# A change to a kernel

A Trainium2 kernel in raw Bass. Each change is traced through the code before it is run; then its result is given, and at the end why.

## The inputs

From the reference program:

~~~python
D_MODEL = 1024
BATCH = 1
SEQ = 256
DEPTH = 1
CHUNK = 64
Q_BLOCK = 128
EPS = 1e-6
FOX_HEADS = 4
FOX_DIM = 128
GDN_HEADS = 4
GDN_DK = 128
GDN_DV = 128
GDN_CONV = 4
SB_HEADS = 4
SB_DIM = 128
MEM_TOKENS = 256
MEM_HEADS = 4
MEM_DIM = 128
D_FF = 2816
FFN_CONV = 3
N_BRANCH = 3
FOX_W = FOX_HEADS * FOX_DIM
GDN_KW = GDN_HEADS * GDN_DK
GDN_VW = GDN_HEADS * GDN_DV
SB_W = SB_HEADS * SB_DIM
MEM_W = MEM_HEADS * MEM_DIM
IN_SPLITS = (
    FOX_W, FOX_W, FOX_W, FOX_HEADS,
    GDN_KW, GDN_KW, GDN_VW, GDN_HEADS, GDN_HEADS, GDN_VW,
    SB_W, SB_W, SB_W,
    N_BRANCH * D_MODEL,
)
N_IN = sum(IN_SPLITS)
RET_WIDTH = D_MODEL // 2
RET_HEADS = 4
RET_HEAD_DIM = RET_WIDTH // RET_HEADS
CONV_WIDTH = D_MODEL - RET_WIDTH
CONV_GROUPS = 8
CONV_K = 3
MIX_WIDTH = RET_WIDTH + CONV_WIDTH
IN_COLS = 4 * RET_WIDTH + 3 * CONV_WIDTH
CHUNK_2 = 128
ROPE_BASE = 10000.0
N_GROUPS = 8
EXPERTS_PER_GROUP = 8
N_EXPERTS = N_GROUPS * EXPERTS_PER_GROUP
TOP_K = 2
MOE_BLOCK = 128
def setup_inputs(seed=0):
    out = dict(first_inputs(seed))
    for name, value in second_inputs(seed + 1).items():
        if name != "x":
            out[name + "_2"] = value
    return out
def setup_inputs(seed=0):
    import zlib
    import numpy as np
    out = dict(_drawn_inputs(seed))
    spreads = {}
    factors = {'fox_qnorm': 5.192,
     'fox_knorm': 7.632,
     'gdn_onorm': 3.56,
     'gate_bias': 8.0,
     'norm_xq': 8.0,
     'norm_mem': 8.0,
     'mq_norm': 8.0,
     'mk_norm': 8.0,
     'ffn_conv_b': 4.565,
     'ret_gn_w_2': 5.577,
     'norm2_w_2': 3.207,
     'router_g_b_2': 8.0,
     'router_e_b_2': 8.0,
     'final_norm_w_2': 2.845}
    for name, (base, spread) in spreads.items():
        noise = np.random.default_rng([zlib.crc32(name.encode()), seed]).standard_normal(out[name].shape)
        drawn = base * np.exp(spread * noise) if base else spread * noise
        out[name] = __import__('jax').numpy.asarray(drawn.astype(out[name].dtype))
    for name, factor in factors.items():
        out[name] = (out[name] * factor).astype(out[name].dtype)
    return out
~~~

## The kernel

This version passes the check below. Parts that the changes do not touch are left out, as marked.

~~~python
from contextlib import ExitStack
import numpy as np
import concourse.bass as bass
from concourse import mybir
ALU = mybir.AluOpType
ACT = mybir.ActivationFunctionType
F32 = mybir.dt.float32
I32 = mybir.dt.int32
BF16 = mybir.dt.bfloat16
F32R = mybir.dt.float32r
AX = mybir.AxisListType.X
P = 128
T = 256
TT = T // P
D = 1024
DC = D // P
# ... lines 17 to 20 left out
E = 64
CAP = 32
GROUP = 4
NG = E // GROUP
MAXPASS = T // CAP
# ... lines 26 to 29 left out
SLOT = 4096
UNIT = 2048
RAW = 5
HIGH = 3
def columns(*parts):
    at, n = {}, 0
    for name, width in parts:
        at[name] = slice(n, n + width)
        n += width
    return at, n
C1, NC1 = columns(("ident", P), ("ones", 256), ("inv1024", P), ("eps", 1), ("before", P), ("slots", CAP),
                  ("outranks", E), ("steps", MAXPASS - 1),
                  ("inv128", P), ("tri", P), ("fox_mask", 384), ("sb_neg", 384), ("sb_mask", 384), ("chunk_mask", P),
                  ("levels", P * len(LEVELS)), ("sel", H * 256), ("negsel", H * P), ("reset", T))
C1_EARLY = C1["inv128"].start
C2, NC2 = columns(("rot", P), ("cosq", T), ("sinq", T), ("cosk", T), ("sink", T), ("decay", H * 384))
SM, NSM = columns(("norm_mix", DC), ("norm_xq", DC), ("norm_mem", DC), ("norm_ffn", DC), ("norm1", DC),
                  ("norm2", DC), ("final", DC), ("fox_q", 1), ("fox_k", 1), ("gdn_o", 1), ("mq", 1), ("mk", 1),
                  ("ret_gn", H), ("gate_b", 3 * DC), ("gdn_conv", 48), ("ffn_conv", 6 * FC), ("ffn_b", 2 * FC),
                  ("conv2", 12), ("rows", 3))
# ... lines 50 to 54 left out
for _j in range(FC // 2):
    UNITS += [f"U{_c}" for _c in (2 * _j + 2, 2 * _j + 3) if _c < FC] + [f"D{_j}"]
# ... lines 57 to 59 left out
ORDER = {name: n for n, name in enumerate(UNITS)}
def program(nc, c1_in, c2_in, sm_in, rb_in, x_in, mem_in, dense_in, rows_w_in, router_w_in, final_w_in, experts_in, out):
    with ExitStack() as ctx:
        sems = {}
        def sem(name):
            if name not in sems:
                sems[name] = ctx.enter_context(nc.semaphore(name))
            return sems[name]
        WORDS = 57128
        arena_at = -(-nc.sbuf_base // 32) * 32
# ... lines 70 to 76 stand in the diff
            assert at + int(np.prod(shape)) <= WORDS, (name, at, shape)
            t = nc.alloc_sbuf_tensor_at(name, [P, *shape], dtype, offset=arena_at + 4 * at)
            return t[(slice(None),) * (1 + len(shape))]
        def rounded(name, at, *shape):
            return placed(name, at, shape, F32R)
        def carve(stage, at, *parts):
            tensors = {}
            for name, *shape in parts:
                tensors[name] = placed(f"{stage}_{name}", at, shape)
                at += int(np.prod(shape))
            return tensors, at
        A, FREE = carve("a", 0, ("gdn_qk", H, 2, T), ("gdn_v", H, T), ("kd", 2 * H, 2, P), ("k_in", 2 * H, P),
                        ("k_tail", 2 * H, P), ("eg", H, T))
        RING = FREE
        raw = carve("w", RING, ("raw", RAW, UNIT))[0]["raw"]
        w_low = rounded("w_low", RING, RAW, UNIT)
# ... lines 93 to 101 stand in the diff
                      ("sb_q", H, T), ("sb_k", H, T), ("sb_v", TT, 512), ("gz", H, T), ("v_in", 2 * H, P),
                      ("state", H, P), ("s", 2, 384), ("pt", 2, 384), ("vnew", 512), ("rows", 6, T), ("tok", TT, 24), ("st", 32), ("rows_w", DC, ROWS_W))
        A.update(AB)
        A["tmp"] = carve("a", _ - DC * ROWS_W, ("tmp", 512))[0]["tmp"]
        A["h"] = carve("a", LATE, ("h", DC, T))[0]["h"]
# ... lines 107 to 112 left out
        CHUNK_ROWS = tuple(slice(c * CHUNK, (c + 1) * CHUNK) for c in range(2))
        A["gsb"] = half(sq[:, 4:8, :].rearrange("p a b -> p (a b)"), 512)
        A["tmp2"] = carve("a", LATE, ("tmp2", 4, 512))[0]["tmp2"]
        W4 = H * T
        ya = rounded("ya_high", LATE + 2 * W4, H, T), rounded("ya_low", LATE + 3 * W4, H, T)
        yc = rounded("yc_high", LATE + 5 * W4, H, T), rounded("yc_low", LATE + 6 * W4, H, T)
        yb = rounded("yb_high", LATE + 9 * W4, H, T), rounded("yb_low", LATE + 8 * W4, H, T)
        M_G = LATE + 4 * W4
        m_gained = rounded("m_gained_high", M_G, DC, T), rounded("m_gained_low", M_G + DC * T, DC, T)
        warm_zero = placed("warm_zero", M_G + 2 * DC * T, (P,), BF16)
        A["mixed"] = carve("a", 0, ("mixed", DC, T))[0]["mixed"]
        mixed = rounded("mixed_high", 3 * W4, DC, T), rounded("mixed_low", 5 * W4, DC, T)
        M, _ = carve("m", LATE, ("mem", DC, T), ("hm_hi", DC, T), ("hm_lo", DC, T), ("q", H, T), ("k", H, T), ("v", TT, 512),
                     ("s", 2, 512), ("pt", 2, 512), ("st", 32), ("sq", H, T), ("sq_q", H, T))
        mem_raw = placed("mem_raw", LATE + 2 * W4, (DC, T))
        mem_sq = placed("mem_sq", LATE + 5 * W4, (DC, T))
        hm = rounded("hm_high", LATE + 2 * W4, DC, T), rounded("hm_low", LATE + 4 * W4, DC, T)
        ym = rounded("ym_high", LATE + 6 * W4, H, T), rounded("ym_low", LATE + 7 * W4, H, T)
        F, _ = carve("f", LATE + DC * T, ("y", 3, 2, T), ("sa", 3, T), ("act", 2, T), ("act_hi", 4, T), ("act_lo", 4, T),
                     ("ym", 5, T), ("g_hi", DC, T), ("g_lo", DC, T), ("up", 2, 2, T))
        F_G = LATE + 8 * W4
        act_high, act_low = rounded("act_high", F_G - 13 * T, 4, T), rounded("act_low", F_G - 9 * T, 4, T)
        f_gained = rounded("f_gained_high", F_G, DC, T), rounded("f_gained_low", F_G + DC * T, DC, T)
        R, _ = carve("r", LATE, ("cat", DC, T), ("q", H, T), ("k", H, T), ("kraw", H, T), ("v", TT, 512), ("qraw", H, T),
                     ("g", H, T), ("gb", H, T), ("gc", H, T), ("pt", 2, 384))
        R_AT = {nm: LATE + DC * T + n * W4 for n, nm in enumerate(("q", "k", "kraw", "v", "qraw", "g", "gb", "gc", "pt"))}
        R["c2"] = carve("r", 0, ("c2", NC2))[0]["c2"]
        v_sums = carve("r", NC2, ("v_sums", 8))[0]["v_sums"]
        cat = rounded("cat_high", LATE + 2 * W4, DC, T), rounded("cat_low", LATE + 4 * W4, DC, T)
        R_G = LATE + DC * T + 6 * W4
        R_END = -(-_ // 8) * 8
        r_gained = rounded("r_gained_high", R_G, DC, T), rounded("r_gained_low", R_END, DC, T)
        X, X_END = carve("x", LATE, ("lg", TT, 72), ("one_g", TT, 8), ("el", TT, E), ("r", TT, 64),
                     ("gate", TT, E), ("member", TT, E), ("rank", TT, E), ("htok", TT, D), ("s", TT, GROUP * CAP),
                     ("sg", TT, GROUP * P), ("xt", DC, P), ("sil", P), ("act", P), ("actT", P), ("yb", T),
                     ("scat", T), ("count", 80))
        X["zero"] = placed("x_zero", X_END, (P,), BF16)
        X_END += P // 2
        X["router_w"] = carve("x", X_END + 3 * SLOT, ("router_w", DC, 72))[0]["router_w"]
        sq_last = half(X["htok"][:, 0, 0:2 * T])
        tok_w = carve("y", 0, ("w", D))[0]["w"]
        tok_sq = carve("y", H_AT + 2 * DC * T, ("sq", TT, 4, T))[0]["sq"]
        tok_out = carve("y", H_AT, ("out", TT, D))[0]["out"]
        tok_st = X["r"].rearrange("p a b -> p (a b)")
# ... lines 157 to 163 stand in the diff
        ident = C("ident")
        class Banks:
            def __init__(self, name, banks):
# ... lines 167 to 192 left out
                eng.sem_inc(sem(f"{self.name}_empty{self.units[unit] % len(self.banks)}"), 1)
            def emptied(self, ins, unit):
                ins.then_inc(sem(f"{self.name}_empty{self.units[unit] % len(self.banks)}"), 1)
# ... lines 196 to 218 stand in the diff
        def loaded(name):
            n = place(name)
            return sem(f"unit_loaded{n}"), 16 * (1 + len([u for u in UNITS[:ORDER[name]] if place(u) == n]))
        WEIGHT_PIECES = {UNITS[0]: 4, UNITS[1]: 2}
# ... lines 223 to 243 left out
        block = ctx.enter_context(nc.Block())
        @block.tensor
        def _(pe):
# ... lines 247 to 254 left out
            def chunk_of(pair, *at):
                return [v[(slice(None), *at)] for v in pair]
# ... lines 257 to 326 left out
            def unit_in_pieces(name, steps):
                n, at = ORDER[name], DC // WEIGHT_PIECES[name]
                ps = half(proj.fill(pe, name))
                w = [v.rearrange("p (k n) -> p k n", k=DC) for v in (high(name), low(name))]
                for k in range(DC):
                    if k in steps:
                        steps[k]()
                    if k % at == 0:
                        pe.wait_ge(sem("w_low"), pieces(n) - WEIGHT_PIECES[name] + k // at + 1)
# ... lines 336 to 342 left out
            pe.wait_ge(sem("consts_loaded"), 16)
# ... lines 344 to 346 left out
            pe.wait_ge(sem("late_consts_loaded"), 48)
            ps = aux.fill(pe, "rows")
            for k in range(DC):
                last = mm(ps[0:ROWS_W, 0:T], A["rows_w"][:, k, :], A["h"][:, k, :], start=(k == 0), stop=(k == DC - 1))
            aux.filled(last, "rows")
# ... lines 352 to 358 left out
            pe.wait_ge(sem("late_consts_loaded"), 48)
            pe.wait_ge(sem("gdn_rows"), 1)
            for unit_name, rows_of in (("tok", ((0, 64), (1, 64))), ("tok_beta", ((2, 32),))):
                ps = aux.fill(pe, unit_name)
                for t in range(TT):
                    for j, (row, base) in enumerate(rows_of):
                        o = (len(rows_of) * t + j) * H
                        last = mm(ps[:, o:o + H], A["rows"][base:base + H, row, t * P:(t + 1) * P],
                                  ident[base:base + H, base:base + H], start=True, stop=True)
# ... lines 368 to 370 left out
            for t in range(TT):
                last = mm(ps[:, t * H:(t + 1) * H], A["rows"][0:H, 3, t * P:(t + 1) * P], ident[0:H, 0:H],
# ... lines 373 to 628 left out
            down_ps = [half(aux.fill(pe, f"down{b}")) for b in range(4)]
            def down(j):
                w = parts(f"D{j}", 2)
                ends = j == FC // 2 - 1
                steps = [(c, n) for c in range(2) for n in range(DC)]
                for c, n in sorted(steps, key=lambda step: step[1] // 2) if ends else steps:
# ... lines 635 to 639 left out
                    if ends and c == 1 and n % 2:
                        aux.filled(last, f"down{n // 2}")
                    elif not ends and n == DC - 1:
                        last.then_inc(sem("ffn_act_used"), 1)
                done[f"D{j}"] = aux.full("down3") if ends else (sem("ffn_act_used"), 2 * j + 2)
            up(2); up(3)
            up(4); down(0)
            up(5); down(1)
            for c in range(4, FC, 2):
# ... lines 649 to 651 left out
                down(c // 2)
# ... lines 653 to 770 left out
            ps = aux.fill(pe, "count")
            mm(ps[:, 0:E], C("ones", n=P), X["member"][:, 0, :], start=True, stop=False)
            aux.filled(mm(ps[:, 0:E], C("ones", n=P), X["member"][:, 1, :], start=False, stop=True), "count")
# ... lines 774 to 777 left out
                              X["s"][:, t, :], start=(t == 0), stop=(t == TT - 1))
                return last
# ... lines 780 to 798 stand in the diff
                                  expert_gu(j, k)[:, :, s * P:(s + 1) * P], start=(k == 0), stop=(k == DC - 1))
# ... lines 800 to 806 stand in the diff
                    gather_pair(1)
                    aux.wait_empty(pe, "rank")
                else:
                    for c in range(DC):
                        last = gather(c, 4 + c // 4, c % 4)
                        if c == 3:
                            last.then_inc(sem("xt_lo"), 1)
# ... lines 814 to 824 stand in the diff
                        last = nc.tensor.transpose(psum[:, 7, 256 + t * P:256 + (t + 1) * P],
                                                   X["sg"][:, t, j * P:(j + 1) * P], ident)
# ... lines 827 to 843 stand in the diff
                        for s in range(4):
# ... lines 845 to 854 stand in the diff
            last.then_inc(sem("moe_done"), 1)
        @block.scalar
        def _(act):
            chain = [0]
            ac = nc.scalar.activation
            def link(ins):
                chain[0] += 1
                ins.then_inc(sem("act_chain"), 1)
                act.wait_ge(sem("act_chain"), chain[0])
            warmed = [0]
            def warm(function):
                n = warmed[0]
                ac(warm_out[0:1, n:n + 1], c1[0:1, C1["eps"]], function)
# ... lines 868 to 878 left out
            def mean_root(name):
                act.wait_ge(*aux.full(f"ms_{name}"))
                ps = psum[:, aux.banks[aux.units[f"ms_{name}"] % len(aux.banks)], :]
                link(ac(sq[:, 0, :], ps[:, T:2 * T], ACT.Sqrt, scale=1.0 / (32 * D), bias=C("eps")))
# ... lines 883 to 908 left out
            act.dma_start(sm, sm_in).then_inc(sem("small_loaded"), 16)
# ... lines 910 to 913 left out
            def first_high(name, q):
                n = UNIT // WEIGHT_PIECES[name]
# ... lines 916 to 931 left out
            act.wait_ge(sem("consts_loaded"), 16)
# ... lines 933 to 938 left out
            for nm, first in (("gq", 0), ("gk", H), ("gv", 2 * H)):
                for u in range(2):
                    if nm == "gv":
                        ps = half(proj.wait(act, f"{nm}{u}"))
                    else:
                        ahead({"gq": "gv1", "gk": f"gz{u}"}[nm], 0)
                        act.wait_ge(sem("up_scaled"), first // 2 + u + 1)
                        ps = A[f"fox_{nm[1]}"][:, 2 * u:2 * u + 2, :]
                    for i in range(2):
                        ch = first + 2 * u + i
# ... lines 949 to 951 left out
            ps = aux.wait(act, "rows")
            rw = A["rows"]
            ac(rw[0:H, 4, :], ps[0:H, 0:T], ACT.Abs, bias=S_("rows", 0, 0, H))
            ac(rw[64:64 + H, 4, :], ps[64:64 + H, 0:T], ACT.Abs, bias=S_("rows", 2, 64, H))
            link(ac(rw[32:32 + H, 2, :], ps[32:32 + H, 0:T], ACT.Sigmoid))
            ac(rw[0:H, 4, :], rw[0:H, 4, :], ACT.Exp, scale=-1.0)
            ac(A["st"][64:64 + H, 30:31], S_("rows", 1, 64, H), ACT.Exp)
# ... lines 959 to 1036 left out
            def solve_evac(lv, c):
                ps = aux.wait(act, f"x{lv}{c}")
                rows = CHUNK_ROWS[c]
# ... lines 1040 to 1193 left out
            def tap(c):
                if c == 5 or c >= 6 and c % 2 == 0:
                    ahead(f"D{c // 2 - 2}")
# ... lines 1197 to 1217 left out
            ahead(f"D{FC // 2 - 2}")
# ... lines 1219 to 1221 left out
            ahead(f"D{FC // 2 - 1}")
# ... lines 1223 to 1301 left out
            ac(X["count"][:, 20:22], ps[:, 0:2], ACT.Sqrt, bias=C("eps")).then_inc(sem("n2_root"), 1)
            act.wait_ge(sem("n2_factor"), 1)
            def keep_htok(hf):
                for t in range(TT):
                    ps = proj.wait(act, f"htok{t}{hf}")
                    ac(X["htok"][:, t, hf * 512:(hf + 1) * 512], ps, ACT.Copy,
                       scale=X["count"][:, 22 + t:23 + t]).then_inc(sem("htok"), 1)
# ... lines 1309 to 1312 left out
            for t in range(TT):
                last = ac(X["r"][:, t, 8:16], X["lg"][:, t, 0:8], ACT.Exp, bias=X["r"][:, t, 1:2],
                          scale=X["count"][:, 22 + t:23 + t], accum_out=X["r"][:, t, 2:3])
            last.then_inc(sem("router_exp"), 1)
            act.wait_ge(sem("expert_max"), 1)
            for t in range(TT):
                last = ac(X["r"][:, t, 40:48], X["r"][:, t, 32:40], ACT.Exp, bias=X["r"][:, t, 4:5],
                          scale=X["count"][:, 22 + t:23 + t])
# ... lines 1321 to 1331 left out
            def group_pass(i, first=False):
                if not first:
                    act.wait_ge(sem("xt_lo"), i + 2)
                    ac(X["xt"][:, 0:4, :], half(psum[:, 4, :], P), ACT.Copy).then_inc(sem("xt_lo_kept"), 1)
                for j in range(GROUP):
                    q = i * GROUP + (j + 1)
                    act.wait_ge(sem("gate_up"), q + 3)
                    ac(X["sil"], psum[:, GU_BANK[j % 2], 0:P], ACT.Silu).then_inc(sem("e_silu"), 1)
                    act.wait_ge(sem("scatter"), q)
                    ac(X["scat"], psum[:, 7, 256:512], ACT.Copy).then_inc(sem("scatter_kept"), 1)
# ... lines 1342 to 1350 stand in the diff
            for t in range(TT):
                last = ac(tok_sq[:, t, :, :], psum[:, 0:4, t * T:(t + 1) * T], ACT.Square, accum_out=tok_st[:, t:t + 1])
            link(last)
            ac(tok_st[:, 2:4], tok_st[:, 0:2], ACT.Sqrt, scale=1.0 / D, bias=C("eps")).then_inc(sem("root_ready"), 1)
        @block.vector
        def _(dve):
            V = nc.vector
            chain = [0]
            def link(ins):
                chain[0] += 1
                ins.then_inc(sem("dve_chain"), 1)
                dve.wait_ge(sem("dve_chain"), chain[0])
# ... lines 1363 to 1414 left out
            def first_low(name, q):
                n = UNIT // WEIGHT_PIECES[name]
# ... lines 1417 to 1439 left out
            def conv(nm, u):
# ... lines 1441 to 1443 left out
                for s in (1, 2, 3):
                    for i in range(2):
                        ch = 2 * n + i
                        o = conv_dst(ch)[:, s:T]
                        ins = V.scalar_tensor_tensor(o, ps[:, i, 0:T - s], S_("gdn_conv", 4 * ch + 3 - s), o,
                                                     ALU.mult, ALU.add)
# ... lines 1450 to 1467 left out
            dve.wait_ge(sem("late_consts_loaded"), 48)
            ps = aux.wait(dve, "rows")
            dve.wait_ge(sem("rows_ln"), 1)
            rw = A["rows"]
            V.tensor_scalar(rw[0:H, 4, :], ps[0:H, 0:T], S_("rows", 0, 0, H), 0.0, ALU.add, ALU.min)
            link(V.tensor_scalar(rw[64:64 + H, 4, :], ps[64:64 + H, 0:T], S_("rows", 2, 64, H), 0.0, ALU.add, ALU.max))
            V.tensor_tensor(rw[0:H, 4, :], rw[0:H, 4, :], rw[0:H, 5, :], ALU.subtract)
            link(V.tensor_tensor(rw[64:64 + H, 4, :], rw[64:64 + H, 4, :], rw[64:64 + H, 5, :], ALU.add))
            aux.emptied(V.tensor_tensor_scan(rw[0:H, 3, :], C("ones", H), rw[0:H, 4, :], 0.0, ALU.mult, ALU.add), "rows")
            link(V.tensor_scalar(rw[64:64 + H, 4, :], rw[64:64 + H, 4, :], A["st"][64:64 + H, 30:31], -1.0, ALU.mult, ALU.mult))
            dve.sem_inc(sem("fox_c"), 1)
            link(V.tensor_tensor_scan(rw[64:64 + H, 0, :], C("reset", H, base=64), rw[64:64 + H, 4, :], 0.0, ALU.mult, ALU.add))
# ... lines 1480 to 1554 left out
            def solve_sub(lv, c, nm):
                ps = aux.wait(dve, f"{nm}{lv}{c}")
                rows = CHUNK_ROWS[c]
# ... lines 1558 to 1799 left out
            for b in range(4):
                ps = aux.wait(dve, f"down{b}")
# ... lines 1802 to 1865 left out
            def conv_taps(u):
                dve.wait_ge(sem("conv_tap"), u + 1)
                for s in (1, 2):
                    for i in range(2):
                        ch = 2 * u + i
                        o = R["cat"][:, H + ch, s:T]
                        last = V.scalar_tensor_tensor(o, R["gc"][:, ch, 0:T - s], S_("conv2", 3 * ch + 2 - s), o,
                                                      ALU.mult, ALU.add)
# ... lines 1874 to 1910 left out
            for i in range(2):
                ps = proj.wait(dve, f"o211_{i}")
                link(V.tensor_tensor(x[:, 6 + i, :], x[:, 6 + i, :], ps[:, 0:T], ALU.add))
# ... lines 1914 to 1920 left out
            V.reciprocal(X["count"][:, 22:24], X["count"][:, 20:22]).then_inc(sem("n2_factor"), 1)
            dve.wait_ge(sem("late_consts_loaded"), 48)
            for t in range(TT):
                ps = aux.wait(dve, f"router{t}")
                last = V.scalar_tensor_tensor(lg[:, t, :], rb, X["count"][:, 20 + t:21 + t], ps[:, 0:72], ALU.mult, ALU.add)
# ... lines 1926 to 1929 left out
            def ahead_of(out, values):
# ... lines 1931 to 1936 left out
                link(V.tensor_reduce(out, pairs, AX, ALU.add))
# ... lines 1938 to 1943 left out
            link(V.tensor_reduce(r[:, :, 32:40], X["el"].rearrange("p t (g e) -> p t e g", e=8), AX, ALU.add))
# ... lines 1945 to 1952 left out
            factor = X["count"][:, 22:24].rearrange("p (a b) -> p a b", b=1)
# ... lines 1954 to 1957 left out
            def ranked(g0, n):
                return V.scalar_tensor_tensor(X["rank"][:, :, g0:g0 + n], half(ps[:, 0:2 * E], E)[:, :, g0:g0 + n], 2.0 * T,
                                              X["member"][:, :, g0:g0 + n], ALU.add, ALU.mult)
            link(ranked(0, GROUP))
# ... lines 1962 to 1965 left out
            placed_at(X["rank"][:, :, 0:GROUP], GROUP).then_inc(sem("placed"), 1)
            link(ranked(GROUP, E - GROUP))
            aux.release(dve, "rank")
            def places(g0):
                for t in range(TT):
                    rk = X["rank"][:, t, bass.ds(g0, GROUP)]
                    last = V.tensor_tensor(half(X["s"][:, t, :], CAP),
                                           C("slots").rearrange("p (a b) -> p a b", a=1).broadcast_to([P, GROUP, CAP]),
                                           rk.rearrange("p (a b) -> p a b", b=1).broadcast_to([P, GROUP, CAP]),
                                           ALU.is_equal)
                last.then_inc(sem("placed"), 1)
            def gated(g0):
                for t in range(TT):
                    gt = X["gate"][:, t, bass.ds(g0, GROUP)]
                    s = X["s"][:, t, :].rearrange("p (a r c) -> p a r c", a=GROUP, r=1).broadcast_to([P, GROUP, 4, CAP])
                    last = V.tensor_tensor(X["sg"][:, t, :].rearrange("p (a r c) -> p a r c", a=GROUP, r=4), s,
                                           gt.rearrange("p (a r c) -> p a r c", r=1, c=1).broadcast_to([P, GROUP, 4, CAP]),
                                           ALU.mult)
                    rk = X["rank"][:, t, bass.ds(g0, GROUP)]
                    last = V.tensor_scalar(rk, rk, -float(CAP), None, ALU.add)
                last.then_inc(sem("places"), 1)
            ps = aux.wait(dve, "count")
            link(V.tensor_reduce(X["count"][:, 0:1], ps[:, 0:E], AX, ALU.max))
# ... lines 1989 to 1996 stand in the diff
            link(V.tensor_tensor(r[:, :, 7:8], r[:, :, 6:7], r[:, :, 2:3], ALU.mult))
            link(V.reciprocal(r[:, :, 7:8], r[:, :, 7:8]))
# ... lines 1999 to 2002 left out
            def group_pass(i, first=False):
                if not first:
                    dve.wait_ge(sem("xt_hi"), i + 2)
                    V.tensor_copy(X["xt"][:, 4:8, :], half(psum[:, 5, :], P)).then_inc(sem("xt_hi_kept"), 1)
                for j in range(GROUP):
# ... lines 2008 to 2014 stand in the diff
                places(g0)
# ... lines 2016 to 2024 stand in the diff
            inverse_root(tok_st[:, 2:4])
            for t in range(TT):
# ... lines 2027 to 2032 left out
        def _(sp):
            for hf in range(2):
                c = slice(hf * DC // 2, (hf + 1) * DC // 2)
                sp.dma_start(x[:, c, :], x_in[:, c, :]).then_inc(sem(f"x_loaded{hf}"), 16)
                c = slice(hf * UNIT // 2, (hf + 1) * UNIT // 2)
                sp.dma_start(raw[:, place(UNITS[0]), c], dense_in[0][:, c]).then_inc(
                    sem("first_half_loaded") if hf == 0 else loaded(UNITS[0])[0], 16)
# ... lines 2040 to 2063 stand in the diff
                    load_early(2, 2000, 4048)
                if n >= RAW:
                    sp.wait_ge(*done[UNITS[n - RAW]])
# ... lines 2067 to 2073 stand in the diff
                    sp.wait_ge(*added(0)(3))
# ... lines 2075 to 2083 stand in the diff
                    load_early(2, EARLY_GU[2] * 1024, 2 * SLOT)
                sp.dma_start(raw[:, place(name), :], dense_in[n]).then_inc(loaded(name)[0], 16)
                if name == "g21":
                    sp.wait_ge(sem("ret_p"), H)
                    load_early(0, 0, EARLY_GU[0] * 1024)
                if name == "o200":
                    sp.wait_ge(sem("ret_o"), H)
                    load_early(2, 4048, EARLY_GU[2] * 1024)
            def load_slot(u):
                raw_at, high_at = UNIT * place(u) - SLOT, UNIT * (ORDER[u] % HIGH)
                assert 0 <= raw_at <= 2 * SLOT - 2 * UNIT
                g = E_W["gu1"].rearrange("p c g f -> p (c g f)")
                load_part(1, raw_at, UNIT, g[:, raw_at:raw_at + UNIT], "gu_loaded1")
# ... lines 2097 to 2113 stand in the diff
            def load_last_slot(i):
                raw_at, n = UNIT * place("o211") - SLOT + i * UNIT // 2, UNIT // 2
                assert ORDER["o211"] % HIGH == 1
                load_part(1, raw_at, n, E_W["gu1"].rearrange("p c g f -> p (c g f)")[:, raw_at:raw_at + n], "gu_loaded1")
                load_part(1, 2 * SLOT + i * n, n, expert_dn[1][:, i, :], "dn_loaded1")
# ... lines 2119 to 2158 stand in the diff
                o = (slice(None), q // 2, slice(q % 2 * 512, (q % 2 + 1) * 512))
                sp.dma_start(out[o], tok_out[o]).then_inc(sem("stored"), 16)
            sp.wait_ge(sem("stored"), 64)
def constants():
    i = np.arange(P)
    c1 = np.zeros((P, NC1), np.float32)
    def put(c, at, name, v):
        c[:, at[name]] = v
    put(c1, C1, "ident", np.eye(P))
    put(c1, C1, "ones", 1.0)
    put(c1, C1, "inv128", 1.0 / P)
    put(c1, C1, "inv1024", 1.0 / D)
    put(c1, C1, "tri", i[:, None] >= i[None, :])
    put(c1, C1, "before", i[:, None] < i[None, :])
    causal = np.where(i[None, :] <= i[:, None], 0.0, NEG)
    put(c1, C1, "fox_mask", np.concatenate([causal, np.zeros((P, P)), causal], 1))
# ... lines 2175 to 2177 left out
    put(c1, C1, "sb_neg", np.where(ok, -1.0, 0.0))
    put(c1, C1, "sb_mask", np.where(ok, 0.0, NEG))
    same = i[:, None] // CHUNK == i[None, :] // CHUNK
    put(c1, C1, "chunk_mask", np.where(same & (i[None, :] >= i[:, None]), 0.0, NEG))
# ... lines 2182 to 2184 left out
    put(c1, C1, "levels", np.concatenate(lv, 1))
    for hd in range(H):
        c1[i % 32 == hd, C1["sel"].start + hd * 256:C1["sel"].start + (hd + 1) * 256] = 1.0
        c1[i % 32 == hd, C1["negsel"].start + hd * P:C1["negsel"].start + (hd + 1) * P] = -1.0
    put(c1, C1, "slots", 2 * T + np.arange(CAP)[None, :])
    n = np.arange(E)
    put(c1, C1, "outranks", np.where(n % 8 < n // 8, 0.0, np.finfo(np.float32).tiny)[None, :])
    put(c1, C1, "reset", (np.arange(T) % CHUNK != 0)[None, :])
    put(c1, C1, "steps", CAP * np.arange(1, MAXPASS)[None, :])
    put(c1, C1, "eps", EPS)
    c2 = np.zeros((P, NC2), np.float32)
    hf = P // 2
# ... lines 2197 to 2214 left out
    return c1, c2
def kernel(**inputs):
# ... lines 2217 to 2222 left out
    def tile(w):
        return w.reshape(-1, P, w.shape[1]).transpose(1, 0, 2)
    c1, c2 = constants()
    sm = np.zeros((P, NSM), f32)
    def put(name, v):
        sm[:, SM[name]] = v
# ... lines 2229 to 2233 left out
    for name, key in (("gdn_conv", "gdn_conv"), ("ffn_conv", "ffn_conv"), ("conv2", "conv_w_2")):
        w = a[key][0]
        put(name, w.reshape(w.shape[0], -1, P).transpose(2, 1, 0).reshape(P, -1))
    r0 = SM["rows"].start
    sm[0:H, r0] = a["fox_fbias"][0]
    sm[64:64 + H, r0 + 1] = a["gdn_a_log"][0]
    sm[64:64 + H, r0 + 2] = a["gdn_dt_bias"][0]
# ... lines 2241 to 2247 left out
    for j, name in enumerate(("ff", "gb", "ga")):
        rows_w[:, :, 32 * j:32 * j + H] = tile(col[name])
    win2, wo2 = a["w_in_2"][0], a["w_o_2"][0]
    dense = np.empty((len(UNITS), P, UNIT), f32)
    def lay(name, w):
        dense[ORDER[name]] = tile(w).reshape(P, UNIT)
        if name == "o211":
            dense[ORDER[name]] = tile(w).reshape(P, DC, 2, P).transpose(0, 2, 1, 3).reshape(P, UNIT)
    def lay_all(name, w, width):
        for u in range(w.shape[1] // width):
# ... lines 2258 to 2260 left out
    for bn, b in enumerate("abc"):
        for hf in range(2):
            lay_all(f"g{b}{hf}", col["gate"][:, bn * D + hf * 512:bn * D + (hf + 1) * 512], 256)
        lay_all(f"o{b}_", a[f"w_o{b}"][0], 512)
    for hf in range(2):
# ... lines 2266 to 2271 left out
    up, dn = a["w_up"][0], a["w_down"][0]
    for c in range(FC):
        lay(f"U{c}", np.concatenate([up[:, c * P:(c + 1) * P], up[:, (FC + c) * P:(FC + c + 1) * P]], 1))
    for j in range(FC // 2):
        lay(f"D{j}", dn[j * 256:(j + 1) * 256])
    for j, name in enumerate(("q2", "k2", "v2", "g2", "gb2", "gc2", "u2")):
        lay_all(name, win2[:, j * 512:(j + 1) * 512], 256)
    router_w = np.ascontiguousarray(tile(np.concatenate(
        [a["router_g_w_2"][0], a["router_e_w_2"][0].transpose(1, 0, 2).reshape(D, E)], 1)))
    rb = np.ascontiguousarray(np.broadcast_to(
        np.concatenate([a["router_g_b_2"][0], a["router_e_b_2"][0].reshape(-1)])[None, :], (P, 72)))
    final_w = np.ascontiguousarray(np.broadcast_to(a["final_norm_w_2"].reshape(1, D), (P, D)).astype(f32))
    experts = np.empty((E, P, 3 * SLOT), f32)
    ev = experts.reshape(E, P, 3, SLOT)
    gub = np.stack([a["w_gate_2"][0], a["w_up_2"][0]], 2).reshape(E, DC, P, 1024).transpose(0, 2, 1, 3)
    ev[:, :, 0] = gub[:, :, 0:4].reshape(E, P, SLOT)
    ev[:, :, 1] = gub[:, :, 4:8].reshape(E, P, SLOT)
    ev[:, :, 2] = a["w_down_2"][0].reshape(E, 4, P, D).transpose(0, 2, 1, 3).reshape(E, P, SLOT)
# ... lines 2290 to 2294 left out
    for name, v in (("c1", c1), ("c2", c2), ("small", sm), ("router_b", rb), ("x_t", features(a["x"])),
# ... lines 2296 to 2298 left out
        args.append(nc.dram_tensor(name, v.shape, mybir.dt.from_np(v.dtype), kind="ExternalInput").ap())
    args.append(nc.dram_tensor("out_t", (P, TT, D), F32, kind="ExternalOutput").ap())
# ... lines 2301 to 2303 left out
    return np.ascontiguousarray(got.transpose(1, 0, 2).reshape(T, D))[None]
~~~

## The check

Each version is built for the chip and then run in the instruction-level simulator with its race detector on. The run must end, and the outputs must be finite and agree with the reference within bounds. A version can fail by a data race, a semaphore race, a deadlock, NaN or inf, wrong values, a read of memory that it has not written, or a refusal by the build. The simulator fills memory that was never written with NaN and refuses most reads of bytes that still belong to an earlier tile.

## Change 1, to the kernel above

~~~diff
--- before.py
+++ after.py
@@ -70,7 +70,7 @@
         arena = ctx.enter_context(nc.sbuf_tensor("arena", [P, WORDS], F32))
         psum = ctx.enter_context(nc.psum_tensor("psum", [P, 8, 512], F32))
         warm_out = ctx.enter_context(nc.sbuf_tensor("warm_out", [P, 16], F32))
-        n_iter_i = ctx.enter_context(nc.sbuf_tensor("n_iter_i", [P, 1], I32))
+        last_pass_i = ctx.enter_context(nc.sbuf_tensor("last_pass_i", [P, 1], I32))
         def half(v, w=T):
             return v.rearrange("p (a b) -> p a b", b=w)
         def placed(name, at, shape, dtype=F32):
@@ -93,9 +93,10 @@
         w_high = rounded("w_high", RING + RAW * UNIT, HIGH, UNIT)
         RINGS_END = RING + (RAW + HIGH) * UNIT
         assert RINGS_END == 6 * SLOT, RINGS_END
-        B, LATE = carve("all", RINGS_END, ("c1", NC1), ("sm", NSM), ("rb", 72), ("x", DC, T), ("h", DC, T), ("h_lo", DC, T),
+        B, LATE = carve("all", RINGS_END, ("c1", C1_EARLY), ("sm", NSM), ("rb", 72), ("c1_late", NC1 - C1_EARLY),
+                        ("x", DC, T), ("h", DC, T), ("h_lo", DC, T),
                         ("sq", DC, T))
-        c1, sm, rb, x, h, sq = (B[k] for k in ("c1", "sm", "rb", "x", "h", "sq"))
+        c1, c1_late, sm, rb, x, h, sq = (B[k] for k in ("c1", "c1_late", "sm", "rb", "x", "h", "sq"))
         H_AT = LATE - 3 * DC * T
         h_high, h_low = rounded("h_high", H_AT, DC, T), rounded("h_low", H_AT + DC * T, DC, T)
         AB, _ = carve("a", LATE, ("t", 2 * H, P), ("u", 2 * H, P), ("fox_q", H, T), ("fox_k", H, T), ("fox_v", TT, 512),
@@ -157,7 +158,8 @@
         def C(name, rows=P, lo=0, n=None, base=0):
             s = C1[name]
             n = s.stop - s.start if n is None else n
-            return c1[base:base + rows, s.start + lo:s.start + lo + n]
+            at = s.start + lo
+            return c1[base:base + rows, at:at + n] if at < C1_EARLY else c1_late[base:base + rows, at - C1_EARLY:at - C1_EARLY + n]
         def S_(name, i=0, base=0, rows=P):
             c = SM[name].start + i
             return sm[base:base + rows, c:c + 1]
@@ -196,23 +198,26 @@
         proj = Banks("proj", (0, 1, 2, 3))
         aux = Banks("aux", (4, 5, 6, 7))
         GU_BANK = (6, 4)
-        E_W, E_END = carve("e", 0, *((f"{nm}{b}", *shape) for b in range(2)
-                                 for nm, shape in (("gu", (DC, 2, 512)), ("dn", (4, D)))))
-        assert E_END == RINGS_END
-        E_W["gu2"] = carve("e", X_END, ("gu2", DC, 2, 512))[0]["gu2"]
-        E_W["dn2"] = carve("e", H_AT + DC * T, ("dn2", 4, D))[0]["dn2"]
-        E_W["gu3_lo"] = carve("e", RINGS_END + C1_EARLY, ("gu3_lo", DC // 2, 2, 512))[0]["gu3_lo"]
-        E_W["gu3_hi"] = carve("e", H_AT - DC * T, ("gu3_hi", DC // 2, 2, 512))[0]["gu3_hi"]
-        E_W["dn3"] = carve("e", X_END + 2 * SLOT, ("dn3", 4, D))[0]["dn3"]
+        EXPERT = 3 * SLOT
+        EXPERT_AT = (0, EXPERT, X_END, LATE - EXPERT)
+        E_W = {}
+        for j in range(GROUP):
+            whole = carve("e", EXPERT_AT[j], (f"all{j}", EXPERT))[0][f"all{j}"]
+            E_W[f"all{j}"] = whole
+            E_W[f"gu{j}"] = whole[:, 0:2 * SLOT].rearrange("p (c g f) -> p c g f", g=2, f=512)
+            E_W[f"dn{j}"] = whole[:, 2 * SLOT:EXPERT].rearrange("p (c d) -> p c d", d=D)
+        assert 2 * EXPERT == RINGS_END
         expert_dn = [E_W[f"dn{j}"] for j in range(GROUP)]
+        GU_PIECES = (2, 5, 4, 1)
+        DN_PIECES = (2, 3, 1, 1)
+        SECOND_PIECES = (5, 2, 2, 3)
+        LOADED_BY = [GU_PIECES[j] + SECOND_PIECES[j] - 1 for j in range(GROUP)]
         EARLY_GU = {0: 3, 2: 5}
         assert NC2 <= EARLY_GU[0] * 1024
         assert X_END + 2000 >= R_AT["gb"] and X_END + 4048 >= R_AT["pt"]
         assert R_END <= X_END + EARLY_GU[2] * 1024 + 304
         def expert_gu(j, k):
-            if j < 3:
-                return E_W[f"gu{j}"][:, k, :, :]
-            return E_W["gu3_lo"][:, k, :, :] if k < DC // 2 else E_W["gu3_hi"][:, k - DC // 2, :, :]
+            return E_W[f"gu{j}"][:, k, :, :]
         LAST = len(UNITS) - 1
         def place(name):
             return (ORDER[name] - LAST - 1) % RAW
@@ -780,19 +785,18 @@
             def gather_pair(q):
                 gather(2 * q, 4 + q % 2, 0)
                 gather(2 * q + 1, 4 + q % 2, 1).then_inc(sem("xt_lo" if q < 2 else "xt_hi"), 1)
-            def gate_up(i, j, first=False):
-                loads = {0: 2 if first else 5, 1: 5, 2: 4, 3: 1}[j]
-                pe.wait_ge(sem(f"gu_loaded{j}"), (i + loads) * 16)
+            def gate_up(i, j, first=False, is_last=False):
+                pe.wait_ge(sem(f"gu_loaded{j}"), 16 * GU_PIECES[j] if first else (i + LOADED_BY[j]) * 16)
                 for k in range(DC):
-                    if first and k % 2 == 0:
+                    if first and j == 0 and k % 2 == 0:
                         if k:
                             gather_pair(k // 2 + 1) if k < DC - 2 else None
                         pe.wait_ge(sem("xt_lo_kept" if k < DC // 2 else "xt_hi_kept"), k // 2 % 2 + 1)
                     elif j == 0 and k == DC // 2:
                         pe.wait_ge(sem("xt_hi_kept"), i + 2)
-                    if j == 3 and k == DC // 2:
+                    if j == 3 and k == DC // 2 and (first or is_last):
                         add_zeros(24)
-                        pe.wait_ge(sem("gu_loaded3_hi"), (i + 2) * 16)
+                        pe.wait_ge(sem("gu_loaded3_hi"), 32 if first else 48)
                     for s in range(4):
                         last = mm(half(psum[32 * s:32 * s + 32, GU_BANK[j % 2], 0:256], P),
                                   X["xt"][:, k, CAP * j:CAP * (j + 1)],
@@ -800,7 +804,7 @@
                     if first and j == 0 and k in (1, 3, 5):
                         last.then_inc(sem("gate_up"), 1)
                 last.then_inc(sem("gate_up"), 1)
-            def group_pass(i, first=False):
+            def group_pass(i, first=False, is_last=False):
                 pe.wait_ge(sem("placed"), i + 1)
                 if first:
                     gather_pair(0)
@@ -814,11 +818,11 @@
                     last.then_inc(sem("xt_hi"), 1)
                     pe.wait_ge(sem("xt_lo_kept"), i + 2)
                 gate_up(i, 0, first)
-                gate_up(i, 1)
+                gate_up(i, 1, first)
                 for j in range(GROUP):
                     q = i * GROUP + (j + 1)
                     if j >= 2:
-                        gate_up(i, j)
+                        gate_up(i, j, first, is_last)
                     if j == 0:
                         pe.wait_ge(sem("places"), i + 1)
                     for t in range(TT):
@@ -827,17 +831,23 @@
                     last.then_inc(sem("scatter"), 1)
                     pe.wait_ge(sem("e_act"), q)
                     nc.tensor.transpose(psum[:, GU_BANK[j % 2], 256:384], X["act"], ident).then_inc(sem("e_turned"), 1)
-                    if j == 3:
+                    in_halves = j == 3 and (first or is_last)
+                    if in_halves:
                         add_zeros(16)
                     pe.wait_ge(sem("e_actT"), q)
                     pe.wait_ge(sem("scatter_kept"), q)
-                    pe.wait_ge(sem(f"dn_loaded{j}"), (i + {0: 2, 1: 3, 2: 2, 3: 1}[j]) * 16)
+                    if first:
+                        pe.wait_ge(sem(f"dn_loaded{j}"), 16 * DN_PIECES[j])
+                    elif in_halves:
+                        pe.wait_ge(sem("dn_loaded3"), 32)
                     for c in range(4):
-                        if j == 3 and c == 2:
-                            pe.wait_ge(sem("dn_loaded3_hi"), (i + 1) * 16)
+                        if in_halves and c == 2:
+                            pe.wait_ge(sem("dn_loaded3_hi"), 16 if first else 32)
                         for s in range(4):
                             last = mm(psum[32 * s:32 * s + 32, 7, 0:256], X["actT"][:, CAP * c:CAP * (c + 1)],
                                       expert_dn[j][:, c, s * T:(s + 1) * T], start=(c == 0), stop=(c == 3))
+                        if first and j == 0 and c < 3:
+                            last.then_inc(sem("down"), 1)
                     last.then_inc(sem("down"), 1)
                     pe.wait_ge(sem("e_y"), q)
                     for t in range(TT):
@@ -845,10 +855,11 @@
                             last = mm(psum[:, s, t * T:(t + 1) * T], X["scat"][32 * s:32 * s + 32, t * P:(t + 1) * P],
                                       X["yb"][32 * s:32 * s + 32, :], start=False, stop=False, skip_group_check=True)
             group_pass(0, True)
-            pe.wait_ge(sem("n_iter"), 1)
-            n_iter = pe.value_load(n_iter_i[0:1, 0:1], min_val=NG, max_val=NG * MAXPASS)
-            with pe.Fori(1, n_iter) as i:
+            pe.wait_ge(sem("last_pass"), 1)
+            last_pass = pe.value_load(last_pass_i[0:1, 0:1], min_val=NG - 1, max_val=NG * MAXPASS - 1)
+            with pe.Fori(1, last_pass) as i:
                 group_pass(i)
+            group_pass(last_pass, is_last=True)
             for b in range(4):
                 last = mm(psum[:, b, 0:2], X["zero"][:, 0:P], X["zero"][:, 0:2], start=False, stop=True,
                           skip_group_check=True)
@@ -1342,9 +1353,9 @@
                     act.wait_ge(sem("e_turned"), q)
                     ac(X["actT"], psum[:, GU_BANK[j % 2], 256:384], ACT.Copy).then_inc(sem("e_actT"), 1)
             group_pass(0, True)
-            act.wait_ge(sem("n_iter"), 1)
-            n_iter = act.value_load(n_iter_i[0:1, 0:1], min_val=NG, max_val=NG * MAXPASS)
-            with act.Fori(1, n_iter) as i:
+            act.wait_ge(sem("last_pass"), 1)
+            last_pass = act.value_load(last_pass_i[0:1, 0:1], min_val=NG - 1, max_val=NG * MAXPASS - 1)
+            with act.Fori(1, last_pass + 1) as i:
                 group_pass(i)
             warm(ACT.Sqrt)
             act.wait_ge(sem("moe_done"), 1)
@@ -1989,8 +2000,8 @@
             link(V.tensor_scalar(X["count"][:, 8:8 + MAXPASS - 1], C("steps"), X["count"][:, 0:1], float(NG),
                                  ALU.is_lt, ALU.mult))
             link(V.tensor_reduce(X["count"][:, 1:2], X["count"][:, 8:8 + MAXPASS - 1], AX, ALU.add))
-            link(V.tensor_scalar(X["count"][:, 1:2], X["count"][:, 1:2], float(NG), None, ALU.add))
-            V.tensor_copy(n_iter_i[:, :], X["count"][:, 1:2]).then_inc(sem("n_iter"), 1)
+            link(V.tensor_scalar(X["count"][:, 1:2], X["count"][:, 1:2], float(NG - 1), None, ALU.add))
+            V.tensor_copy(last_pass_i[:, :], X["count"][:, 1:2]).then_inc(sem("last_pass"), 1)
             dve.wait_ge(sem("router_exp"), 2)
             link(V.tensor_tensor(r[:, :, 40:48], r[:, :, 40:48], r[:, :, 56:64], ALU.mult))
             link(V.tensor_reduce(r[:, :, 6:7], r[:, :, 40:48], AX, ALU.add))
@@ -2008,7 +2019,7 @@
                     q = i * GROUP + (j + 1)
                     dve.wait_ge(sem("e_silu"), q)
                     V.tensor_tensor(X["act"], X["sil"], psum[:, GU_BANK[j % 2], P:2 * P], ALU.mult).then_inc(sem("e_act"), 1)
-                    dve.wait_ge(sem("down"), q)
+                    dve.wait_ge(sem("down"), q + 3)
                     V.tensor_copy(X["yb"], psum[:, 7, 0:256]).then_inc(sem("e_y"), 1)
                 g0 = ((i + 1) % NG) * GROUP
                 dve.wait_ge(sem("places"), i + 1)
@@ -2016,9 +2027,9 @@
                 dve.wait_ge(sem("placed"), i + 2)
                 gated(g0)
             group_pass(0, True)
-            dve.wait_ge(sem("n_iter"), 1)
-            n_iter = dve.value_load(n_iter_i[0:1, 0:1], min_val=NG, max_val=NG * MAXPASS)
-            with dve.Fori(1, n_iter) as i:
+            dve.wait_ge(sem("last_pass"), 1)
+            last_pass = dve.value_load(last_pass_i[0:1, 0:1], min_val=NG - 1, max_val=NG * MAXPASS - 1)
+            with dve.Fori(1, last_pass + 1) as i:
                 group_pass(i)
             dve.wait_ge(sem("moe_done"), 1)
             dve.wait_ge(sem("final_w_loaded"), 16)
@@ -2040,24 +2051,15 @@
             def load_part(e, at, n, dst, landed):
                 sp.dma_start(dst, experts_in[bass.ds(e, 1), :, at:at + n].rearrange("a p w -> p (a w)")
                              ).then_inc(sem(landed), 16)
-            def load_gate_up(e, j):
-                load_part(e, 0, 2 * SLOT, E_W[f"gu{j}"].rearrange("p c g f -> p (c g f)"), f"gu_loaded{j}")
             def load_early(j, at, to):
                 load_part(j, at, to - at, E_W[f"gu{j}"].rearrange("p c g f -> p (c g f)")[:, at:to], f"gu_loaded{j}")
-            def load_gate_up3(e, nm):
-                load_part(e, SLOT * (nm == "gu3_hi"), SLOT, E_W[nm].rearrange("p c g f -> p (c g f)"),
-                          "gu_loaded3" if nm == "gu3_lo" else "gu_loaded3_hi")
-            def load_down(e, j):
-                if j < 3:
-                    load_part(e, 2 * SLOT, SLOT, expert_dn[j].rearrange("p c d -> p (c d)"), f"dn_loaded{j}")
-                    return
-                for hf, landed in enumerate(("dn_loaded3", "dn_loaded3_hi")):
-                    load_part(e, 2 * SLOT + hf * UNIT, UNIT,
-                              expert_dn[j][:, 2 * hf:2 * hf + 2, :].rearrange("p c d -> p (c d)"), landed)
+            def load_down_half(e, hf, landed):
+                load_part(e, 2 * SLOT + hf * UNIT, UNIT,
+                          expert_dn[e][:, 2 * hf:2 * hf + 2, :].rearrange("p c d -> p (c d)"), landed)
             for n, name in enumerate(UNITS):
                 if n == RAW:
                     sp.dma_start(A["rows_w"], rows_w_in).then_inc(sem("late_consts_loaded"), 16)
-                    sp.dma_start(c1[:, C1_EARLY:], c1_in[:, C1_EARLY:]).then_inc(sem("late_consts_loaded"), 16)
+                    sp.dma_start(c1_late, c1_in[:, C1_EARLY:]).then_inc(sem("late_consts_loaded"), 16)
                     sp.dma_start(rb, rb_in).then_inc(sem("late_consts_loaded"), 16)
                 if name == "o211":
                     sp.wait_ge(sem("cat"), H)
@@ -2067,7 +2069,7 @@
                 if n == 0:
                     continue
                 if n == 2:
-                    sp.dma_start(c1[:, 0:C1_EARLY], c1_in[:, 0:C1_EARLY]).then_inc(sem("consts_loaded"), 16)
+                    sp.dma_start(c1, c1_in[:, 0:C1_EARLY]).then_inc(sem("consts_loaded"), 16)
                 if n == ORDER["oa_1"] + RAW:
                     sp.dma_start(mem_raw, mem_in).then_inc(sem("mem_loaded"), 16)
                 if name == "U4":
@@ -2075,9 +2077,9 @@
                     sp.dma_start(R["c2"], c2_in).then_inc(sem("c2_loaded"), 16)
                     sp.dma_start(X["router_w"], router_w_in).then_inc(sem("c2_loaded"), 16)
                 if name == "U12":
-                    load_down(3, 3)
+                    load_part(2, 2 * SLOT, SLOT, expert_dn[2].rearrange("p c d -> p (c d)"), "dn_loaded2")
                 if name == "U16":
-                    load_gate_up3(3, "gu3_lo")
+                    load_early(3, 0, SLOT)
                 if name == "U20":
                     load_early(0, EARLY_GU[0] * 1024, 2 * SLOT)
                 if n == ORDER["k21"] + RAW:
@@ -2097,17 +2099,14 @@
                 if high_at == 0:
                     load_part(1, 3 * UNIT, UNIT, g[:, 3 * UNIT:], "gu_loaded1")
                 else:
-                    load_down_half(1, high_at // UNIT - 1)
-            def load_down_half(e, hf):
-                load_part(e, 2 * SLOT + hf * UNIT, UNIT, expert_dn[e][:, 2 * hf:2 * hf + 2, :].rearrange("p c d -> p (c d)"),
-                          f"dn_loaded{e}")
+                    load_down_half(1, high_at // UNIT - 1, "dn_loaded1")
             sp.wait_ge(*done["g21"])
-            load_down_half(2, 0)
-            load_down_half(0, 0)
+            load_down_half(3, 0, "dn_loaded3")
+            load_down_half(0, 0, "dn_loaded0")
             sp.wait_ge(sem("cat"), 2 * H)
             load_early(2, 0, 2000)
             sp.wait_ge(*done["o200"])
-            load_down_half(0, 1)
+            load_down_half(0, 1, "dn_loaded0")
             for u in ("o201", "o210"):
                 sp.wait_ge(*done[u])
                 load_slot(u)
@@ -2119,40 +2118,47 @@
             sp.wait_ge(*proj.full("o211_0"))
             load_last_slot(0)
             sp.wait_ge(sem("sq_read"), 1)
-            load_down_half(2, 1)
+            load_down_half(3, 1, "dn_loaded3_hi")
             sp.wait_ge(*done["o211"])
             load_last_slot(1)
-            g = E_W["gu3_hi"].rearrange("p c g f -> p (c g f)")
+            g = E_W["gu3"].rearrange("p c g f -> p (c g f)")
             sp.wait_ge(*proj.full(f"htok{TT - 1}1"))
-            load_part(3, SLOT + UNIT, UNIT, g[:, UNIT:], "gu_loaded3_hi")
+            load_part(3, SLOT + UNIT, UNIT, g[:, SLOT + UNIT:], "gu_loaded3_hi")
             sp.wait_ge(sem("x_kept"), 4)
-            load_part(3, SLOT, UNIT, g[:, 0:UNIT], "gu_loaded3_hi")
-            def load_next(e, i, j):
-                sp.wait_ge(sem("gate_up"), i * GROUP + j)
-                if j < 3:
-                    load_gate_up(e, j)
-                else:
-                    load_gate_up3(e, "gu3_lo")
-                    load_gate_up3(e, "gu3_hi")
-                sp.wait_ge(sem("down"), i * GROUP + (j - 3))
-                load_down(e, j)
-            g = E_W["gu0"].rearrange("p c g f -> p (c g f)")
+            load_part(3, SLOT, UNIT, g[:, SLOT:SLOT + UNIT], "gu_loaded3_hi")
+            def load_second(j, at, to):
+                load_part(GROUP + j, at, to - at, E_W[f"all{j}"][:, at:to], f"gu_loaded{j}")
             for q in range(4):
                 sp.wait_ge(sem("gate_up"), q + 1)
-                load_part(GROUP, q * UNIT, UNIT, g[:, q * UNIT:(q + 1) * UNIT], "gu_loaded0")
+                load_second(0, q * UNIT, (q + 1) * UNIT)
             sp.wait_ge(sem("gate_up"), GROUP + 1)
-            load_gate_up(GROUP + 1, 1)
+            load_second(1, 0, 2 * SLOT)
             for j in range(2):
-                sp.wait_ge(sem("down"), j + 1)
-                load_down(GROUP + j, j)
+                sp.wait_ge(sem("down"), j + 4)
+                load_second(j, 2 * SLOT, EXPERT)
             for j in range(2, GROUP):
-                load_next(GROUP + j, 1, j)
-            sp.wait_ge(sem("n_iter"), 1)
-            n_iter = sp.value_load(n_iter_i[0:1, 0:1], min_val=NG, max_val=NG * MAXPASS)
-            with sp.Fori(2, n_iter) as i:
+                sp.wait_ge(sem("gate_up"), GROUP + j)
+                if j == 3:
+                    load_second(3, 0, SLOT)
+                load_second(j, SLOT if j == 3 else 0, 2 * SLOT)
+                sp.wait_ge(sem("down"), j + 4)
+                load_second(j, 2 * SLOT, EXPERT)
+            def load_expert(i, j):
+                sp.wait_ge(sem("down"), i * GROUP + j)
+                load_part(sp.snap((i % NG) * GROUP + j), 0, EXPERT, E_W[f"all{j}"], f"gu_loaded{j}")
+            sp.wait_ge(sem("last_pass"), 1)
+            last_pass = sp.value_load(last_pass_i[0:1, 0:1], min_val=NG - 1, max_val=NG * MAXPASS - 1)
+            with sp.Fori(2, last_pass) as i:
                 for j in range(GROUP):
-                    load_next(sp.snap((i % NG) * GROUP + j), i, j)
-            sp.wait_ge(sem("gate_up"), n_iter * GROUP + 3)
+                    load_expert(i, j)
+            for j in range(GROUP - 1):
+                load_expert(last_pass, j)
+            sp.wait_ge(sem("down"), last_pass * GROUP + 3)
+            e = sp.snap((last_pass % NG) * GROUP + 3)
+            for at, n, landed in ((0, SLOT, "gu_loaded3"), (SLOT, SLOT, "gu_loaded3_hi"), (2 * SLOT, UNIT, "dn_loaded3"),
+                                  (2 * SLOT + UNIT, UNIT, "dn_loaded3_hi")):
+                load_part(e, at, n, E_W["all3"][:, at:at + n], landed)
+            sp.wait_ge(sem("gate_up"), last_pass * GROUP + (GROUP + 3))
             sp.dma_start(tok_w, final_w_in).then_inc(sem("final_w_loaded"), 16)
             for q in range(4):
                 sp.wait_ge(sem("result"), q + 1)
~~~

### Trace

1. Hunks in order.
- `n_iter_i` becomes `last_pass_i`.
- `c1` splits into `c1` (`C1_EARLY` words) and `c1_late`, placed after `sm` and `rb`, before `x`. `C` picks between them.
- `E_W`: four tensors `all{j}` of 12288 words at `0, EXPERT, X_END, LATE - EXPERT`, with `gu{j}` and `dn{j}` as views. New piece counts.
- PE `gate_up`: new `gu_loaded{j}` and `gu_loaded3_hi` thresholds; `first` reaches every j.
- PE `group_pass`: `dn_loaded` waits only on the first and last pass; three extra `down` increments; last pass peeled.
- ACT and DVE loop to `last_pass + 1`. DVE adds `NG - 1` and waits `down` at `q + 3`.
- SP: the early loads of dn2 and dn3 swap; second-pass loads count on `gu_loaded{j}`; one DMA per expert afterwards; expert 3 of the last pass in four pieces.

2. Layout. `C1_EARLY` = 128+256+128+1+128+32+64+7 = 744. `NSM` = 56+5+4+24+48+132+44+12+3 = 328 with FC = 22. In bytes these are 2976, 1312 and 288 (`rb`), all multiples of 32. The carve total is unchanged, so `LATE` and `H_AT` do not move.

3. What does `all3` cover? `x, h, h_lo, sq` are 4 × 2048 = 8192 words ending at `LATE`. So words 0:4096 of `all3` are the tail of `c1_late`, 4096:6144 are `x`, 6144:8192 `h`, 8192:10240 `h_lo`, 10240:12288 `sq`.
Can it reach back into `rb`, which the router reads long after `U16`? `c1_late` = 128+128+1152+128+1024+512+256 + 128·len(LEVELS) = 3328 + 128·L. `LEVELS` is left out. The old `gu3_lo` took 4096 words from `C1_EARLY` on. With L = 5 it would have covered 128 words of `sm`, including `norm1`, `norm2` and `final`, at `U16`, which the old result excludes. So L ≥ 6 and `c1_late` ≥ 4096: `rb` is untouched. With L = 6 the bytes loaded at `U16` hold exactly the same constants as before.

4. Direct uses of `c1`. The printed one, `c1[0:1, C1["eps"]]`, is column 512, inside the early part. `ones`, `before`, `slots`, `outranks`, `steps` and `ident` lie wholly below 744, so no name straddles the split. Uses in left-out lines are not printed. Both constant DMAs match shapes: `c1` with `c1_in[:, 0:C1_EARLY]`, `c1_late` with `c1_in[:, C1_EARLY:]`.

5. First-pass loads against the bytes they replace.
- `load_down_half(3, 0, "dn_loaded3")` writes `h_lo` after `done["g21"]`, the wait that guarded `h_lo` when it held dn2.
- `load_down_half(3, 1, "dn_loaded3_hi")` writes `sq` after `sq_read`.
- `g[:, SLOT + UNIT:]` is `h`, after `htok11` is full; `g[:, SLOT:SLOT + UNIT]` is `x`, after `x_kept` ≥ 4.
- dn2 at `U12` writes `X_END + 2*SLOT`, the old dn3 bytes at the old point.
Each byte of `all{j}` that PE reads in pass 0 is written through a view of `all{j}` first.

6. First-pass counts. `gu_loaded0`: `U20` and `g21`, 2. `gu_loaded1`: 5, as in the old `loads`. `gu_loaded2`: 0:2000, 2000:4048, 4048:5120, 5120:8192, 4. `gu_loaded3`: 1; `gu_loaded3_hi`: 2, wait 32. `dn_loaded0`: 2; `dn_loaded1`: one half in `load_slot` plus two in `load_last_slot`, 3; `dn_loaded2`: 1; `dn_loaded3`: 1; `dn_loaded3_hi`: 16 at `c == 2`. All equal `GU_PIECES` and `DN_PIECES`.
The Trainium skill page "DMA: Bandwidth & Descriptors" warns that two DMAs in flight on one semaphore can fill each other's count. Here every wait asks for the full total issued so far, and the next DMA on `gu_loaded{j}` waits for a `gate_up` increment that PE makes after that wait.

7. `first` on j = 1..3. The gather branch now reads `first and j == 0`, and the `elif` also needs `j == 0`, so j ≥ 1 gathers nothing. All four `xt_*_kept` waits were passed during j = 0. Extra `gate_up` increments stay limited to j = 0, so the count after expert (i, j) is still q + 3.

8. `down` count. Pass 0, j = 0 increments at c = 0, 1, 2 and at the end: 4. Then j = 1, 2, 3 give 5, 6, 7, which is q + 3. DVE waits `q + 3`: 4 for q = 1, so it copies bank 7 only after the `stop` matmul. SP's `down` ≥ `j + 4` matches pass 0. `load_expert(i, j)` waits 4i + j = ((i−1)·4 + j + 1) + 3, the end of down for (i−1, j). ACT's printed `group_pass` has no `down` wait. All increments ride on matmuls, and the Trainium skill page "PSUM — Partial Sum Buffer" states that matmuls start and complete in program order, so each threshold has one meaning. The same order puts the `gate_up(i-1, j)` reads of `gu{j}` before that increment, which closes the overwrite of the whole `all{j}`.

9. Pass 1 totals. `LOADED_BY` = (6, 6, 5, 3). j = 0: 2 + 4 + 1 = 7, wait (1+6)·16. j = 1: 5 + 2 = 7. j = 2: 4 + 2 = 6, wait (1+5)·16. j = 3: 1 + three pieces (0:SLOT, SLOT:2·SLOT, down) = 4, wait (1+3)·16. Each total includes the down part, so the removed `dn_loaded` waits lose nothing.

10. Middle pass, i = 7: `gu_loaded0` = 7 + 6 single loads (passes 2..7) = 13, wait (7+6)·16. One DMA covers gate, up and down, including expert 3's upper half, so the dropped `gu_loaded3_hi` and `dn_loaded3_hi` waits are covered. The row is 49152 contiguous bytes per partition on both sides, below the 64 KiB case of the DMA page. `add_zeros` leaves the middle passes; its body is left out.

11. Last pass, at least 15, so never pass 1. `gu_loaded3` gains one piece: 4 + 13 + 1 = 18 = 15 + 3, covering k = 0..3. `gu_loaded3_hi` goes 32 → 48, `dn_loaded3` 16 → 32, `dn_loaded3_hi` 16 → 32, each as waited. `final_w` into words 0:1024 (`gu0`) waits `gate_up` ≥ 4·last + 7, the final count. `tok_sq` and `tok_out` in `sq`, `h`, `h_lo` follow `moe_done`, after PE has waited on all four pieces and finished its dn3 reads.

12. Trip counts. `last_pass` = old `n_iter` − 1. PE runs 0, 1..last−1, last; ACT and DVE run 0, 1..last; SP loads 2..last−1, then last. The expert index (15 % 16)·4 + 3 = 63 is in range.

13. Deadlock? PE's pass 0 order is gu0, gu1, down0, down1, gu2, down2, gu3, down3. SP waits `gate_up` 1..5, `down` 4, 5, `gate_up` 6, `down` 6, `gate_up` 7, `down` 7, which is the same order, and none of those PE steps needs a second-pass load. In pass i PE needs only loads released by pass i−1. DVE raises `last_pass` before its first `group_pass`. No cycle forms.

14. Weighing. Every threshold matches its increments and every moved load keeps a wait that frees its bytes. The riskiest new access is the single DMA over all of `all3`, lying on `c1_late`, `x`, `h`, `h_lo` and `sq`; it is closed by `sp.wait_ge(sem("down"), i * GROUP + j)` together with the size found in step 3. What remains open is unprinted: direct `c1` slices, and the build's handling of `last_pass + 1` and the peeled pass. The forecast is a pass.

Verdict before the run: it passes the check (chance of passing: 80 in 100).

### Result

The version passed the check. It also gave the right result on a Trainium2 chip.

## Why change 1 passed

A near version read memory that it had not written, or went out of bounds:

~~~text
RuntimeError: Attempt to read data for sbuf tensor e_gu0_169 (id: 129) accessed memory that's potentially conflicting with
  - e_all0_177 (line 78, 
~~~

From that version to this one:

~~~diff
--- before.py
+++ after.py
@@ -199,13 +199,13 @@
         aux = Banks("aux", (4, 5, 6, 7))
         GU_BANK = (6, 4)
-        E_W, E_END = carve("e", 0, *((f"{nm}{b}", *shape) for b in range(2)
-                                 for nm, shape in (("gu", (DC, 2, 512)), ("dn", (4, D)))))
-        assert E_END == RINGS_END
         EXPERT = 3 * SLOT
         EXPERT_AT = (0, EXPERT, X_END, LATE - EXPERT)
-        for j in (2, 3):
-            E_W.update(carve("e", EXPERT_AT[j], (f"gu{j}", DC, 2, 512), (f"dn{j}", 4, D))[0])
+        E_W = {}
         for j in range(GROUP):
-            E_W[f"all{j}"] = carve("e", EXPERT_AT[j], (f"all{j}", EXPERT))[0][f"all{j}"]
+            whole = carve("e", EXPERT_AT[j], (f"all{j}", EXPERT))[0][f"all{j}"]
+            E_W[f"all{j}"] = whole
+            E_W[f"gu{j}"] = whole[:, 0:2 * SLOT].rearrange("p (c g f) -> p c g f", g=2, f=512)
+            E_W[f"dn{j}"] = whole[:, 2 * SLOT:EXPERT].rearrange("p (c d) -> p c d", d=D)
+        assert 2 * EXPERT == RINGS_END
         expert_dn = [E_W[f"dn{j}"] for j in range(GROUP)]
         GU_PIECES = (2, 5, 4, 1)
~~~

The weak spot is the new name `all{j}`. From the second pass on, `load_second`, `load_expert` and the last pass's four pieces for expert 3 write the experts' weights through ``E_W[f"all{j}"]``, while PE reads them through `expert_gu` and `expert_dn`. It holds because `gu{j}` and `dn{j}` are views of that same tensor: `whole[:, 0:2 * SLOT].rearrange(...)` and `whole[:, 2 * SLOT:EXPERT].rearrange(...)`. Writer and reader share one allocation.

The near version carved `gu{j}`, `dn{j}` and `all{j}` as separate tensors over the same words. Its message names the pair: a read of `e_gu0_169` conflicting with `e_all0_177`. The instruction is not named. It is likely PE's `gate_up` for expert 0 in pass 1, reading words that `load_second(0, ...)` had written under `all0`.

The rule comes from the check and the message, not from a skill page: the simulator refuses most reads under one tensor of bytes last written under another. The kernel before the change had no `all{j}`, and its loads and reads went through the same tensors: `gu0` to `gu2`, `gu3_lo`, `gu3_hi` and `dn{j}`. The near version's addresses are the same; on a chip it is not run.

From the third pass on, ordering rests on `sp.wait_ge(sem("down"), i * GROUP + j)` before each overwrite, and on `(i + LOADED_BY[j]) * 16`, with `LOADED_BY` = (6, 6, 5, 3), before the first read of each expert; the last pass's expert 3 has further waits for its later pieces.

The trace in hindsight. Step 1 holds the deciding fact, `gu{j}` and `dn{j}` "as views"; step 5 used it for pass 0 only, whose bytes are "written through a view of `all{j}` first". The near version broke the shared allocation, likely on pass 1 reads, which the trace checked for counts but not by name. Step 14 ranked the single DMA over `all3`, closed by ordering and size, as the main risk instead.

Step 11 is false in "`tok_sq` and `tok_out` in `sq`, `h`, `h_lo`": `tok_out` is `TT`·`D` = 2048 words from `H_AT`, which is `h` only.

Step 2 assumed `H` = 4 and `FC` = 22. Step 3 inferred at least six `LEVELS` from left-out lines. Step 10 noted that the body of `add_zeros` is unprinted. The result settles the doubts on direct `c1` slices, `last_pass + 1` and the peeled pass.

To carry over. When a change merges several SBUF loads into one DMA under a new tensor name, check on every pass that the readers' operands are views of the tensor the DMA writes, not separate tensors placed at the same address.
